# A change to a kernel

A Trainium2 kernel in raw Bass. Each change is traced through the code before it is run; then its result is given, and at the end why.

## The inputs

From the reference program:

~~~python
D_MODEL = 1024
BATCH = 1
SEQ = 1024
DEPTH = 1
DEC_BATCH = 1
DEC_SEQ = 512
PAST_LEN = 128
GRID_W = 64
N_BRANCH = 3
BRANCH_W = D_MODEL // 2
NA_HEAD_DIM = 64
NA_HEADS = BRANCH_W // NA_HEAD_DIM
NA_KH = 8
NA_KW = 16
NA_QC = 16
NA_KB = NA_QC + NA_KW
NA_NCB = GRID_W // NA_QC
DN_HEAD_DIM = 128
DN_HEADS = BRANCH_W // DN_HEAD_DIM
DN_CHUNK = 64
CONV_W = 4
LRU_WIDTH = BRANCH_W
LRU_BLOCKS = 8
LRU_BLOCK_W = LRU_WIDTH // LRU_BLOCKS
LRU_C = 8.0
D_FF = 4 * D_MODEL
SPLIT_SIZES = (3 * BRANCH_W, 3 * BRANCH_W, BRANCH_W, 2 * DN_HEADS, 2 * DN_HEADS, LRU_WIDTH, LRU_WIDTH, N_BRANCH * D_MODEL)
D_IN_PROJ = sum(SPLIT_SIZES)
NORM_EPS = 1e-6
kernel_name = "hybrid_na_gdn_rglru_encoder"
~~~

The reference program's inputs, by name, type and shape:

~~~text
x_prompt: float32 [1, 1024, 1024]
x_sample: float32 [1, 512, 1024]
norm1: float32 [1, 1024]
w_in: float32 [1, 1024, 7696]
na_rpb: float32 [1, 8, 15, 31]
dn_conv_w: float32 [1, 4, 1536]
dn_a_log: float32 [1, 2, 4]
dn_dt_bias: float32 [1, 2, 4]
dn_norm: float32 [1, 128]
lru_conv_w: float32 [1, 4, 512]
lru_conv_b: float32 [1, 512]
lru_w_r: float32 [1, 2, 8, 64, 64]
lru_b_r: float32 [1, 2, 512]
lru_w_i: float32 [1, 2, 8, 64, 64]
lru_b_i: float32 [1, 2, 512]
lru_lam: float32 [1, 2, 512]
w_br: float32 [1, 3, 512, 1024]
w_out: float32 [1, 1024, 1024]
norm2: float32 [1, 1024]
w_mlp1: float32 [1, 1024, 4096]
w_mlp2: float32 [1, 4096, 1024]
norm_f: float32 [1024]
~~~

## The kernel

This version passes the check below. Parts that the changes do not touch are left out, as marked.

~~~python
from contextlib import ExitStack
import concourse.bass as bass
import numpy as np
from concourse import mybir
F32 = mybir.dt.float32
F32R = mybir.dt.float32r
U8 = mybir.dt.uint8
ACT = mybir.ActivationFunctionType
ALU = mybir.AluOpType
AX = mybir.AxisListType
P = 128
D = 1024
KD = D // P
SEG = [(0, 1024), (1024, 512)]
T = 1536
NT = T // P
TB = 512
NTB = T // TB
EPS = 1e-6
BW = 512
CW = 4
# ... lines 22 to 25 left out
NDR = 2 * NA_KH - 1
NDC = 2 * NA_KW - 1
NEG = -1e30
HEADS = 4
# ... lines 30 to 42 left out
class Space:
# ... lines 44 to 52 left out
    def sb(self, name, shape, dt=F32):
        return self.ctx.enter_context(self.nc.sbuf_tensor(f"{self.name}_{name}", [P] + list(shape), dt))
    def over(self, first, second, shape, dt, other):
        with self.nc.sbuf_tensor(f"{self.name}_{first}", [P] + list(shape), dt) as t:
            pass
        return t, self.sb(second, shape, other)
    def ps(self, name, shape):
        return self.ctx.enter_context(self.nc.psum_tensor(f"{self.name}_{name}", [P] + list(shape), F32))
    def sem(self, name):
        self.sems.append(self.nc.alloc_semaphore(name=f"{self.name}_{name}"))
        return self.sems[-1]
# ... lines 64 to 71 left out
        made, cut = s.sem("made"), s.sem("cut")
# ... lines 73 to 81 left out
class Chain:
    def __init__(self, eng, sem, i, per):
        self.eng, self.sem, self.i, self.per, self.n = eng, sem, i, per, 0
    def add(self, ins):
        ins.then_inc(self.sem, 1)
        self.n += 1
        return ins
    def link(self, ins):
        self.add(ins)
        self.wait()
    def wait(self):
        self.eng.wait_ge(self.sem, self.i * self.per + self.n)
    def end(self):
        assert self.n == self.per, self.n
# ... lines 96 to 106 left out
NA_COLS = 2 * NA_KW
# ... lines 108 to 138 left out
PADW = T + 6
# ... lines 140 to 146 left out
def conv_steps(dve, c, out, xpad, cw, bias=None):
# ... lines 148 to 157 left out
def front(nc, sources, gain, w, proj, o_t, conv_w, conv_b, w_r, b_r, w_i, b_i, lam, u_hi, u_lo, ident, ones, rpb, v_mid, near,
          bias_t, g_rows, cols, a_log, dt_bias, dn_w, dn_y):
    CT = BW // P
# ... lines 161 to 194 left out
    with Space(nc, "pj") as s:
# ... lines 196 to 200 left out
        bias = s.sb("bias", [2, 2, CT])
# ... lines 202 to 209 left out
        def placed(shapes):
            with ExitStack() as region:
                return [region.enter_context(nc.sbuf_tensor(f"pj_{name}", [P] + shape, F32)) for name, shape in shapes]
        x, xn, uf, junk = placed([("x", [XR, D]), ("xn", [2, D]), ("uf", [2, KD, P]), ("junk", [D])])
        xpad, xc, gt, ti, a, rt, m, tg, sg, h = placed([("xpad", [PADW])] + [(v, [T]) for v in (
# ... lines 215 to 230 left out
        loaded, gate_in, param_in, stored, zeroed = (s.sem(v) for v in ("loaded", "gate_in", "param_in", "stored", "zeroed"))
# ... lines 232 to 238 left out
        chain, conv_chain, conv_done, gates_mm, params_done, exp_ready, exp_done = (s.sem(v) for v in (
# ... lines 240 to 242 left out
        gelu_sq, gelu_poly, gelu_in, gelu_th, gg_done, sum_done, out_done = (s.sem(v) for v in (
# ... lines 244 to 270 left out
        def _(sp):
# ... lines 272 to 308 left out
            def near_run(ty, c, n, at, frm):
                row = NDR * NA_COLS
# ... lines 311 to 322 left out
            def bias_tables(p):
                if p == 2:
                    sp.wait_ge(shut_made, 1)
                    flat = near.rearrange("n c k -> (n c) k")
# ... lines 327 to 467 left out
        def _(act):
# ... lines 469 to 521 left out
            for p in range(1, NSL + 1):
                if is_gate[p - 1]:
# ... lines 524 to 527 left out
                    act.activation(stage[:, b].rearrange("p (a n) -> p a n", a=NTB), acc[:, b * NTB:(b + 1) * NTB], ACT.Tanh,
                                   scale=0.5).then_inc(ev_tanh, 1)
# ... lines 530 to 682 left out
        def _(dve):
# ... lines 684 to 769 left out
            for p in range(1, NSL + 1):
# ... lines 771 to 799 left out
                if i is not None:
# ... lines 801 to 805 left out
                    dve.sem_inc(conv_done, 1)
# ... lines 807 to 818 left out
                if p == DN0 - 1:
                    dve.wait_ge(dcw_in, 16 * NDU)
                    flat = dcw[:].rearrange("p u j -> p (u j)")
                    dve.tensor_scalar(flat, flat, 0.5, None, ALU.mult).then_inc(dcw_done, 1)
                    dve.wait_ge(dcw_done, 1)
                c = dn(p, 0)
                if c is not None:
# ... lines 826 to 830 left out
                    dc = Chain(dve, dn_chain, c, 2 * CW)
                    conv_steps(dve, dc, yd[:, c % NYB], xq[:, c % 2], dcw[:, c])
                    dve.sem_inc(dn_conv, 1)
# ... lines 834 to 851 left out
                if i is not None:
                    dve.scalar_tensor_tensor(tg[:], tg[:], 1.0, gt[:], ALU.add, ALU.mult).then_inc(gg_done, 1)
                    dve.wait_ge(gelu_th, i + 1)
# ... lines 855 to 871 stand in the diff
    U = NH_PAIR * NA_UNITS
    NBB = 4
    NVG = 8
    KMAX = max(na_keys(g)[1] for g in range(NR // NA_GROUP)) * NA_COLS
# ... lines 876 to 881 left out
    def table(u):
        i, g, j = unit(u)[:3]
        return LOADS.index((i, g, NA_TYPE[j]))
    def group(u):
        i, k = divmod(u, NA_UNITS)
        return (i, k) if u < U and k < NVG else None
# ... lines 888 to 900 stand in the diff
        scored, biased, exped, recip, normed, turned, copied, mixed, out_done, v_turned, v_copied, seen = (s.sem(x) for x in (
            "scored", "biased", "exped", "recip", "normed", "turned", "copied", "mixed", "out_done", "v_turned", "v_copied",
            "seen"))
        mask_chain, mask_work = s.sem("mask_chain"), s.sb("mask_work", [P])
        qt, kt, vt = s.sb("qt", [2, T]), s.sb("kt", [2, T]), s.sb("vt", [2, 2, 2, T // 2])
        bias = s.sb("bias", [NBB, 2, KMAX])
# ... lines 907 to 914 left out
        cut = {"q": NA_GROUP * GRID, "k": 12 * GRID, "v": T // 4}
        @block.sync
        def _(sp):
            def load_qk(i, a):
                for buf, sems, t0, c in ((qt, q_in, 0, cut["q"]), (kt, k_in, NH_PAIR, cut["k"])):
                    sl = slice(c, T) if a else slice(0, c)
                    sp.dma_start(buf[:, i % 2, sl], proj[i + t0, :, sl]).then_inc(sems[a][i % 2], 16)
# ... lines 922 to 925 left out
            def load_bias(n):
# ... lines 927 to 932 left out
                sp.dma_start(bias[:, n % NBB, :, 0:k], src).then_inc(bias_in[n % NBB], 16)
            def store(i, g):
                sp.wait_ge(out_done, i * NA_UNITS + (g + 1) * NA_BLOCKS)
                sl = slice(g * NA_GROUP * GRID, (g + 1) * NA_GROUP * GRID)
                sp.dma_start(o_t[i, :, sl], ot[:, i % 2, sl]).then_inc(stored[i % 2], 16)
# ... lines 938 to 948 left out
            for u in range(U + 4):
                if u == DG_AT:
                    for d in range(2):
                        sp.dma_start(gq[:, 0, d], decay_row(g_rows, 0, d)).then_inc(dg_in, 16)
# ... lines 953 to 973 left out
        def _(pool):
            delta_masks(pool, mask_chain, mask_work, *masks)
            pool.wait_ge(dg_in, 32)
            for n in range(2 * NTB):
                tg, d = divmod(n, 2)
# ... lines 979 to 982 left out
        def _(pe):
# ... lines 984 to 1012 left out
            for u in range(U + 2):
# ... lines 1014 to 1016 left out
                if m >= 0:
# ... lines 1018 to 1020 left out
                    if m >= 2:
                        pe.wait_ge(out_done, m - 1)
# ... lines 1023 to 1032 left out
                if 0 <= m < U:
                    width = unit(m)[-1]
                    for h in range(2):
# ... lines 1036 to 1038 left out
                        for t in range(width // P):
                            last = pe.transpose(ps_t[:, h, t * P:(t + 1) * P], pn[:, m % 2 * 2 + h, t * P:(t + 1) * P], ident[:])
# ... lines 1041 to 1047 stand in the diff
                    n = table(u)
                    dve.wait_ge(bias_in[n % NBB], n // NBB * 16 + 16)
                    dve.wait_ge(scored, u + 1)
                    for h in range(2):
                        if u >= 2:
                            dve.wait_ge(exped, 2 * (u - 2) + h + 1)
                        dve.sem_inc(seen, 1)
# ... lines 1055 to 1068 left out
                if group(u) is not None:
# ... lines 1070 to 1072 left out
                    if i:
                        dve.wait_ge(mixed, u - NA_BLOCKS if rest else u - 2 * NA_BLOCKS + 1)
# ... lines 1075 to 1086 stand in the diff
                    dve.wait_ge(mixed, m + 1)
                    if m % NA_UNITS == 0 and i >= 2:
                        dve.wait_ge(stored[i % 2], 48 * (i // 2))
                    dve.tensor_copy(ot[:, i % 2, g * NA_GROUP * GRID:(g + 1) * NA_GROUP * GRID]
                                    .rearrange("p (r c) -> p r c", c=GRID)[:, :, j * NA_QC:(j + 1) * NA_QC],
                                    ps_o[:, m % 2, 0:P].rearrange("p (r c) -> p r c", c=NA_QC)).then_inc(out_done, 1)
        @block.scalar
        def _(act):
            def delta_decay(e):
                a, j = divmod(e, 4)
                n, q = divmod(a, 2)
# ... lines 1098 to 1106 stand in the diff
                if u < U:
                    width = unit(u)[-1]
                    for h in range(2):
# ... lines 1110 to 1112 left out
                        act.activation(pr[:, u % 2 * 2 + h, 0:width], sc[:, u % 2 * 2 + h, 0:width], ACT.Exp,
                                       bias=nmax[:, 2 * u + h:2 * u + h + 1], scale=-1.0,
                                       accum_out=rsum[:, 2 * u + h:2 * u + h + 1]).then_inc(exped, 1)
                m = u - 1
                if m >= 0:
                    width = unit(m)[-1]
                    for h in range(2):
                        act.wait_ge(turned, 2 * m + h + 1)
                        if m >= 2:
# ... lines 1122 to 1136 stand in the diff
        pool.affine_select(out=tile, in_=tile, compare_op=ALU.is_ge, fill=fill, base=base, pattern=pattern,
                           channel_multiplier=step).then_inc(chain, 1)
    n = 0
    for tile, fill, col, row, base in ((strict[:, 0], -NEG, -1, 1, -1), (strict[:, 1], -NEG, 1, -1, -1),
                                       (incl[:, 0], NEG, 1, -1, 0), (incl[:, 1], NEG, -1, 1, 0)):
        pool.memset(tile, 0.0).then_inc(chain, 1)
        keep(n + 1, tile, [[col, P]], base, row, fill)
        n += 2
    m = BASE
    for d in range(2):
        blocks = work[:].rearrange("p (c two m) -> p c two m", two=2, m=m)[:, :, 1 - d]
        pool.wait_ge(chain, n)
        pool.memset(work[:], 0.0).then_inc(chain, 1)
        pool.wait_ge(chain, n + 1)
        pool.memset(blocks, 1.0).then_inc(chain, 1)
        keep(n + 2, blocks, [[-2 * m, P // (2 * m)], [0, m]], -d * m, 1)
        keep(n + 3, blocks, [[2 * m, P // (2 * m)], [0, m]], m - 1 + d * m, -1)
        pool.wait_ge(chain, n + 4)
        pool.tensor_copy(join[:, d], work[:]).then_inc(chain, 1)
        n += 5
    pool.wait_ge(chain, n)
DCHAINS = [(d, g) for g in range(len(SEG)) for d in range(2)]
STEPS = SEG[0][1] // P
BOTH = SEG[1][1] // P
NG6 = 2 * NTB
ORDER = (0, 3, 4, 5, 1, 2)
GRAMS = (2, 0, 1)
PREP = (4, 5, 0, 1, 3, 2)
NS = 3 * NG6
# ... lines 1166 to 1183 stand in the diff
FIRST_BRANCH = 2
EARLY = BW // P * NTB
def early_piece(early, q):
    qk2, am = early[0:2]
    b = qk2[:, 0] if q < EARLY // 2 else am[:]
    q = q % (EARLY // 2)
    return b.rearrange("p a b n -> p (a b n)")[:, q * TB:(q + 1) * TB]
def early_weights(early):
    return early[2][:, 0].rearrange("p d t -> p (d t)")[:, 2 * T - TB:2 * T]
def strided(buf, at, dims):
    a = buf[:]
    return bass.AP(tensor=a.tensor, offset=a.offset + at, ap=[a.ap[0]] + dims)
def deltanet(nc, proj, dn_y, g_rows, cols, masks, ahead, o_t, norm_w, ident, ones, oz, w_br):
# ... lines 1197 to 1209 stand in the diff
        rb, nb = s.sb("rb", [4, P]), s.sb("nb", [4, P])
        dd0 = kb[:].rearrange("p (a j) n -> p a j n", j=4)
        kd, bv = (kb[:, 2 * NT * x:2 * NT * (x + 1)].rearrange("p (d t) n -> p d t n", d=2) for x in range(2))
        qk2 = s.sb("qk", [2, NG6, 4, P])
        am = s.sb("am", [NG6, 4, P])
        un = s.sb("un", [NG6, 4, P])
        tn = s.sb("tn", [NG6, 4, P])
        ss = s.sb("ss", [4, 4, P])
        work = s.sb("work", [T])
        c1, c2, sol = s.sb("c1", [32, 32]), s.sb("c2", [32, 32]), s.sb("sol", [32, 32])
        part = s.sb("part", [2 * 56])
        nw = s.sb("nw", [1])
        oms, orr, ors = (s.sb(v, [NT]) for v in ("oms", "orr", "ors"))
        ps = s.ps("ps", [8, 4, P])
        early = (qk2, am, gq)
        flat = lambda a: a.rearrange("p a n -> p (a n)")
# ... lines 1226 to 1232 left out
        EGL = {0: 4, 1: 5}
# ... lines 1234 to 1257 left out
        def compact(buf, rows, d):
            return buf[rows, d * NT:(d + 1) * NT].rearrange("p (t j) c -> p t j c", j=4)
        @block.sync
        def _(sp):
            sp.sem_inc(S["stored"], 16)
            sp.dma_start(nw[:], norm_w.rearrange("(p a) -> p a", a=1)).then_inc(S["prm_in"], 16)
# ... lines 1264 to 1270 stand in the diff
                if h >= 2:
                    sp.wait_ge(S["o_mm"], (h - 1) * 24)
                for d in range(2):
                    sp.dma_start(gq[:, h % 2, d], decay_row(g_rows, h, d)).then_inc(S["g_in"], 16)
            def load_z(h):
                sp.dma_start(zt, flat(proj[dsl(h + TILE_Z)].rearrange("a p n -> p a n"))).then_inc(S["z_in"], 16)
            def store(i):
                sp.wait_ge(S["out_done"], i + 1)
                sp.dma_start(flat(o_t[dsl(i + HEADS)].rearrange("a p n -> p a n")), oc[0]).then_inc(S["stored"], 16)
            sp.sem_inc(S["g_in"], 32)
            sp.sem_inc(S["y_in0"], 48)
# ... lines 1282 to 1288 left out
            kb = BW // P
            def load_early(q):
                tb, k = divmod(q, kb)
                sp.dma_start(early_piece(early, q), o_t[FIRST_BRANCH * kb + k, :, tb * TB:(tb + 1) * TB]).then_inc(S["early_in"], 16)
            sp.wait_ge(S["o_mm"], (HEADS - 1) * 24)
# ... lines 1294 to 1299 left out
            sp.wait_ge(S["s_mm"], NS * HEADS)
# ... lines 1301 to 1303 left out
            sp.wait_ge(S["prm_in"], 16)
            sp.wait_ge(S["stored"], 16 * HEADS)
        @block.gpsimd
        def _(pool):
            def masked(out, i, n, mask):
                tg, d = UN[n]
                return pool.tensor_tensor(out, four(gq[:, i % 2, d, tg * TB:(tg + 1) * TB]),
                                          mask[:, d].unsqueeze(1).to_broadcast([P, 4, P]), ALU.add)
            def decayed_queries(i):
                for d in range(2):
# ... lines 1314 to 1320 stand in the diff
                pool.wait_ge(S["wide"], i + 1)
                if i:
                    pool.wait_ge(S["spread"], 2 * i)
                squares = [both, [32, 16], [1, 16]]
                c.link(pool.tensor_copy(strided(sol, 0, squares), strided(c2, 0, squares)))
                c.link(pool.memset(strided(sol, 0, [both, [33, 16]]), 1.0))
# ... lines 1327 to 1342 left out
            for buf in (c1, sol):
                pool.memset(flat(buf[:]), 0.0).then_inc(S["cleared"], 1)
            for buf in (un, tn):
                pool.memset(buf[:].rearrange("p a j n -> p (a j n)"), 0.0).then_inc(S["cleared"], 1)
            pool.wait_ge(S["cleared"], 4)
            pool.sem_inc(S["mask_s"], NG6)
            pool.sem_inc(S["mask_i"], NG6)
# ... lines 1350 to 1364 stand in the diff
                solve(i + 1)
                place(i + 1)
        @block.scalar
        def _(act):
            def out_squares(h):
                act.wait_ge(S["osum"], h + 1)
                act.activation(th[:], oc[0], ACT.Square).then_inc(S["osq"], 1)
# ... lines 1372 to 1397 stand in the diff
                if i:
                    act.wait_ge(S["un0_late"], i * 4)
# ... lines 1400 to 1402 left out
                for q in Q32:
                    act.copy(compact(c1, q, 0), by_direction(am, q, 0)[:, :, :, q]).then_inc(S["cut_a"], 1)
# ... lines 1405 to 1416 left out
            def main(i, more):
# ... lines 1418 to 1422 left out
                for k in range(NS):
# ... lines 1424 to 1428 left out
                    else:
                        for x, y in parts(k // NG6, UN[ORDER[k % NG6]][1]):
# ... lines 1431 to 1433 left out
                        turned(k - T_LAG)
                    if i and k == SQUARES_AT:
# ... lines 1436 to 1443 stand in the diff
                if more:
                    for n in STRICT_LAST:
                        strict_decays(i + 1, n)
                for step in range(STEPS):
# ... lines 1448 to 1454 left out
                    for j, d, t in live_chains(step):
                        act.wait_ge(S["o_mm"], done(i, step, j))
                        if step < BOTH and not last_step(step, j):
                            act.wait_ge(S["st_ev"], kept(i, step, j))
                        act.copy(oc[d][:, t * P:(t + 1) * P], ps[:, o_bank(step, j), 3]).then_inc(S["o_ev"], 1)
                    if more:
                        if step in STRICT_END:
                            strict_decays(i + 1, STRICT_END[step])
                        if step in INCL_END:
                            incl_decays(i + 1, INCL_END[step])
                        if step in EG_IN:
                            row_decays(i + 1, EG_IN.index(step))
                    if step == ZTANH_IN:
                        act.wait_ge(S["z_in"], i * 16 + 16)
                        act.wait_ge(S["onorm"], NTB * i)
# ... lines 1470 to 1478 stand in the diff
            place(0)
            for i in range(HEADS - 1):
                main(i, True)
            main(HEADS - 1, False)
# ... lines 1483 to 1491 stand in the diff
                pe.wait_ge(S["odiag"], h + 1)
                if tb:
                    pe.wait_ge(S["onorm"], NTB * h + tb)
                pe.matmul(flat(ps[:, 3]), ones[:], flat(diag[:, 4 * tb:4 * tb + 4]), start=True, stop=True).then_inc(S["obc"], 1)
            def token_major(i, n):
                if n:
                    pe.wait_ge(S["kt_ev"], i * 12 + 2 * n)
# ... lines 1499 to 1501 left out
                last.then_inc(S["kt_mm"], 1)
            def gram(i, x):
                if x == 0:
                    pe.wait_ge(S[f"y_in{i % 2}"], i // 2 * 48 + 48)
                if x == 2:
                    pe.wait_ge(S["am_done"], i * NG6 + 2)
                    pe.wait_ge(S["qk_done"], i * NG6 + 2)
                tg = GRAMS[x]
# ... lines 1510 to 1513 left out
                last.then_inc(S["gram"], 1)
            def main(i, more):
                if i:
                    pe.wait_ge(S["st_ev"], i * 20)
# ... lines 1518 to 1520 left out
                pe.wait_ge(S["am_done"], i * NG6 + NG6)
                pe.wait_ge(S["qk_done"], i * NG6 + NG6)
                for step in range(NS + T_LAG):
                    if step < NS:
# ... lines 1525 to 1529 left out
                        else:
                            pe.wait_ge(S["u_ev"], i * NS + k - NG6 + 1)
# ... lines 1532 to 1538 left out
                    if U_LAG <= step < NS + U_LAG:
# ... lines 1540 to 1545 left out
                        else:
                            pe.wait_ge(S["t_ev"], i * NTR + k - NG6 + 1)
                        if k >= 2:
                            pe.wait_ge(S["u_ev"], i * NS + k - 1)
                        for j in range(4):
                            for x, y in parts(k // NG6, UN[n][1]):
                                last = pe.matmul(ps[x, 5 + 2 * (k % 2), j, y], tn[x, n, j, x], sbuf_s[k % 4][x, j, y], start=True,
                                                 stop=True, tile_position=(x.start, x.start))
# ... lines 1554 to 1561 stand in the diff
                        k = step - T_LAG
                        n = ORDER[k % NG6]
# ... lines 1564 to 1570 left out
                pe.wait_ge(S["kt_ev"], i * 12 + 12)
                pe.wait_ge(S["t_ev"], i * NTR + NTR)
                if more:
                    pe.wait_ge(S["u_ev"], i * NS + NS - 1)
# ... lines 1575 to 1581 stand in the diff
                        for j, d, t in live:
                            pe.wait_ge(S["st_ev"], kept(i, step - 1, j))
                            if step <= BOTH:
                                pe.wait_ge(S["o_ev"], done(i, step - 1, j))
                            pe.matmul(ps[:, j, 0], y2[:, i % 2, 1, t * P:(t + 1) * P], st[:, j], start=True, stop=True).then_inc(S["ks"], 1)
# ... lines 1587 to 1593 left out
                    for j, d, t in live:
# ... lines 1595 to 1601 left out
                        o = ps[:, o_bank(step, j), 3]
# ... lines 1603 to 1608 stand in the diff
                main(i, True)
            main(HEADS - 1, False)
        @block.vector
        def _(dve):
            def out_sum(h):
# ... lines 1614 to 1620 stand in the diff
            def out_diag(h):
                dve.wait_ge(S["oroot"], h + 1)
                dve.tensor_tensor(diag, ident[:].unsqueeze(1).to_broadcast([P, NT, P]),
                                  ors[:].unsqueeze(2).to_broadcast([P, NT, P]), ALU.mult).then_inc(S["odiag"], 1)
            def out_norm(h, tb):
                dve.wait_ge(S["obc"], NTB * h + tb + 1)
                dve.scalar_tensor_tensor(three(oc[0])[:, tb], three(oc[0])[:, tb], nw[:], flat(ps[:, 3]),
                                         ALU.mult, ALU.mult).then_inc(S["onorm"], 1)
            def out_gate(h):
# ... lines 1630 to 1639 stand in the diff
                dve.wait_ge(S["gram"], i * NTB + GRAMS.index(tg) + 1)
                dve.wait_ge(S["exp_s"], prepared(i, n))
                dve.scalar_tensor_tensor(am[:, n], ps[:, 4 + 2 * (GRAMS.index(tg) % 2)], -1.0, decays, ALU.mult,
                                         ALU.mult).then_inc(S["am_done"], 1)
            def queries(i, n):
                tg = UN[n][0]
                decays = qk2[:, i % 2, n] if i else dd0[:, 2 * n + 1]
                dve.wait_ge(S["gram"], i * NTB + GRAMS.index(tg) + 1)
                dve.wait_ge(S["exp_i"], prepared(i, n))
                dve.tensor_tensor(qk2[:, i % 2, n], ps[:, 5 + 2 * (GRAMS.index(tg) % 2)], decays, ALU.mult).then_inc(S["qk_done"], 1)
            def cut_blocks(i):
                dve.wait_ge(S["am_done"], i * NG6 + NG6)
# ... lines 1652 to 1657 left out
                for q in Q32:
                    dve.transpose(compact(c1, q, 1), by_direction(am, q, 1)[:, :, :, q]).then_inc(S["cut_d"], 1)
# ... lines 1660 to 1680 left out
                    dve.tensor_copy(by_direction(un, q, 0)[:, 1:2, :, q], compact(c1, q, 0)[:, 1:2]).then_inc(S["un0_late"], 1)
# ... lines 1682 to 1694 stand in the diff
                    scores(i, n)
                for n in QK_IN.get(part, ()):
# ... lines 1697 to 1703 stand in the diff
                    dve.wait_ge(S["u_mm"], i * NS + k + 1)
                    dve.sem_inc(S["seen"], 1)
                    if level == 0:
                        last = dve.copy_predicated(un[:, n], join[:, d].unsqueeze(1).to_broadcast([P, 4, P]), ps[:, bank])
# ... lines 1708 to 1714 left out
                    if i:
                        if k == SUM_AT:
                            out_sum(i - 1)
                        if k == MEAN_AT:
                            out_mean(i - 1)
                        if k == DIAG_AT:
                            out_diag(i - 1)
                        if k in NORM_AT:
# ... lines 1723 to 1730 stand in the diff
                    if step:
# ... lines 1732 to 1740 stand in the diff
                    for j, d, t in live:
                        if last_step(step, j):
                            continue
# ... lines 1744 to 1771 stand in the diff
K_READ, K_KEPT = [], []
for _step in range(8):
    for _j, (_d, _g) in enumerate(DCHAINS):
        if _step < SEG[_g][1] // P:
            K_OF[(_step, _j)] = len(K_OF)
            if _step:
# ... lines 1778 to 1784 stand in the diff
        raw = gate[:].rearrange("p a n -> p (a n)")
# ... lines 1786 to 1798 left out
def merge_project(nc, proj, o_t, w_br, w_out, x_tm, under_x, rows, oz, norm_w, ident, ones, shared, w1, w2, gain2, gainf, early):
# ... lines 1800 to 1808 left out
    with Space(nc, "mo") as s:
# ... lines 1810 to 1815 left out
        ps = s.ps("ps", [8, TB])
        w_in = [s.sem(f"w_in{b}") for b in range(3)]
        o_in = [s.sem(f"o_in{b}") for b in range(4)]
        g_in = [s.sem(f"g_in{b}") for b in range(3)]
        x_in = [s.sem(f"x_in{b}") for b in range(NT)]
# ... lines 1821 to 1829 left out
        SPREAD_AT = {3: (0, 1), 4: (2,)}
# ... lines 1831 to 1835 left out
        ROOT_AT = (2, 6)
# ... lines 1837 to 2173 left out
        ps = s.ps("ps", [8, TB])
# ... lines 2175 to 2181 left out
        (squared, meaned, recip, rooted, normed, turned, v_hi_done, v_lo_done, fnormed, stored) = (
            s.sem(x) for x in ("squared", "meaned", "recip", "rooted", "normed", "turned", "v_hi_done", "v_lo_done",
                               "fnormed", "stored"))
# ... lines 2185 to 2437 left out
def trunk(nc, outs, x_prompt, x_sample, norm1, w_in, na_rpb, dn_conv_w, dn_a_log, dn_dt_bias, dn_norm, lru_conv_w,
          lru_conv_b, lru_w_r, lru_b_r, lru_w_i, lru_b_i, lru_lam, w_br, w_out, norm2, w_mlp1, w_mlp2, norm_f):
    with ExitStack() as whole:
# ... lines 2441 to 2449 left out
        ident = whole.enter_context(nc.sbuf_tensor("ident", [P, P], F32))
# ... lines 2451 to 2453 left out
        cols = whole.enter_context(nc.sbuf_tensor("cols", [P, HEADS, 4, NT], F32))
        with ExitStack() as held:
            u_hi = held.enter_context(nc.sbuf_tensor("u_hi", [P, KD, T], F32R))
            u_lo = held.enter_context(nc.sbuf_tensor("u_lo", [P, KD, T], F32R))
            front(nc, rows, norm1[0], w_in[0], proj, o_t, lru_conv_w[0], lru_conv_b[0], lru_w_r[0], lru_b_r[0],
                  lru_w_i[0], lru_b_i[0], lru_lam[0], u_hi, u_lo, ident, ones, na_rpb[0], v_mid, near, bias_t, g_rows, cols, dn_a_log[0], dn_dt_bias[0],
                  dn_conv_w[0], dn_y)
        oz = whole.enter_context(nc.sbuf_tensor("oz", [P, 3, T], F32))
        with ExitStack() as held:
            strict = held.enter_context(nc.sbuf_tensor("strict", [P, 2, P], F32))
# ... lines 2464 to 2470 stand in the diff
            pass
        with ExitStack() as held_all:
            x_tm = held_all.enter_context(nc.sbuf_tensor("x_tm", [P, NT, D], F32))
            held = held_all.enter_context(nc.sbuf_tensor("held", [P, NTB, KD, TB], F32R))
            with nc.sbuf_tensor("m_lo", [P, NTB, KD, TB], F32R) as m_lo:
# ... lines 2476 to 2504 left out
~~~

## The check

Each version is built for the chip and then run in the instruction-level simulator with its race detector on. The run must end, and the outputs must be finite and agree with the reference within bounds. A version can fail by a data race, a semaphore race, a deadlock, NaN or inf, wrong values, a read of memory that it has not written, or a refusal by the build. The simulator fills memory that was never written with NaN and refuses most reads of bytes that still belong to an earlier tile. The race detector takes semaphore waits and drains, with what follows from them, as order. Queue order serves between TensorE's matmuls and transposes, except in the row-tile case below; on another engine it does not order a compute instruction's write after an earlier compute instruction's read, whatever the distance. It also counts as data races, when nothing orders them, two engines on one PSUM bank and 32-partition quadrant, reads included; two matmuls from different row tiles of one tiling mode into one bank and quadrant; and two Pool instructions in which different Q7 cores both read or both write the same 16 partitions, the cores being counted from each operand's start partition. A wait on an engine's compute instruction covers its earlier compute instructions. Most reads of SBUF or PSUM bytes last written under another tensor's name are refused, padding included.

## Change 1, to the kernel above

~~~diff
--- before.py
+++ after.py
@@ -855,17 +855,6 @@
                     dve.wait_ge(gg_done, i + 1)
                     dve.wait_ge(sum_done, i + 1)
                     dve.scalar_tensor_tensor(m[:], m[:], 0.25, tg[:], ALU.mult, ALU.mult).then_inc(out_done, 1)
-def decay_columns(dve, c, cols, col, ncol, cx, gq, lnb, sb):
-    c.link(dve.tensor_copy(col, cols))
-    c.add(dve.tensor_tensor(sb, col[:, 0:2], lnb, ALU.add))
-    c.add(dve.tensor_scalar(ncol, col, -1.0, None, ALU.mult))
-    for d in range(2):
-        g4 = gq[:, d].rearrange("p (t n) -> p t n", n=P)
-        glast = g4[:, :, P - 1] if d == 0 else g4[:, :, 0]
-        c.add(dve.tensor_copy(cx[:, d], col[:, d]))
-        c.add(dve.tensor_tensor(cx[:, 2 + d], glast, col[:, d], ALU.subtract))
-        c.add(dve.tensor_copy(cx[:, 4 + d], glast))
-    c.wait()
 def decay_row(g_rows, h, d):
     return g_rows[bass.ds(h + d * (2 * HEADS + HEADS), 1), :].to_broadcast([P, T])
 def attention(nc, proj, v_mid, bias_t, o_t, ident, masks, dn_y, g_rows, cols, ahead, oz):
@@ -888,13 +877,13 @@
     def groups_to(u):
         return sum(group(x) is not None for x in range(u + 1))
     strict, incl, join = masks
-    y2, gq, kb, col2, ncol2, cx2, lnb, sb2 = ahead
+    y2, gq, kb, gneg, gbeta, cx = ahead
     dd0 = kb[:].rearrange("p (a j) n -> p a j n", j=4)
     DG_AT, DCOL_AT, DY_AT, DEXP_AT = 1, 6, (28, 32, 36), 8
     DEXP = 2 * 2 * NTB * 4
     with Space(nc, "na") as s:
-        dg_in, dy_in, d_cols, d_colexp, d_masked, d_exp, d_chain, d_rates = (s.sem(x) for x in (
-            "dg_in", "dy_in", "d_cols", "d_colexp", "d_masked", "d_exp", "d_chain", "d_rates"))
+        dg_in, dy_in, d_cols, d_masked, d_exp, d_rates = (s.sem(x) for x in (
+            "dg_in", "dy_in", "d_cols", "d_masked", "d_exp", "d_rates"))
         q_in, k_in, v_in = ([[s.sem(f"{x}{a}{b}") for b in range(2)] for a in range(2)] for x in ("q_in", "k_in", "v_in"))
         bias_in = [s.sem(f"bias_in{b}") for b in range(NBB)]
         stored = [s.sem(f"stored{b}") for b in range(2)]
@@ -1041,7 +1030,8 @@
                         last.then_inc(turned, 1)
         @block.vector
         def _(dve):
-            dve.tensor_scalar(lnb[:], cols[:, :, 2:4], 1e-30, None, ALU.max).then_inc(d_rates, 1)
+            dve.tensor_scalar(gbeta[:], cols[:, :, 2:4], 1e-30, None, ALU.max).then_inc(d_rates, 1)
+            dve.tensor_scalar(gneg[:], cols[:, :, 0:2], -1.0, None, ALU.mult).then_inc(d_cols, 1)
             for u in range(U + 2):
                 if u < U:
                     width = unit(u)[-1]
@@ -1075,12 +1065,8 @@
                     dve.tensor_copy(vtm[:, j, 3 * rest:3 * rest + 3], ps_o[:, u % 2, P:4 * P].rearrange("p (t n) -> p t n", n=P)
                                     ).then_inc(v_copied, 1)
                 if u == DCOL_AT:
-                    dve.wait_ge(dg_in, 32)
-                    dc = Chain(dve, d_chain, 0, 9)
                     dve.wait_ge(d_rates, 2)
-                    decay_columns(dve, dc, cols[:, 0], col2[:, 0], ncol2[:, 0], cx2[:, 0], gq[:, 0], lnb[:, 0], sb2[:, 0])
-                    dve.sem_inc(d_cols, 1)
-                    dc.end()
+                    dve.tensor_tensor(gbeta[:], cols[:, :, 0:2], gbeta[:], ALU.add).then_inc(d_cols, 1)
                 m = u - 2
                 if m >= 0:
                     i, g, j = unit(m)[:3]
@@ -1098,9 +1084,9 @@
                 tg, d = divmod(n, 2)
                 t = 4 * tg + j
                 act.wait_ge(d_masked, a + 1)
-                act.activation(dd0[:, a, j], dd0[:, a, j], ACT.Exp, bias=(sb2, ncol2)[q][:, 0, d, t:t + 1],
+                act.activation(dd0[:, a, j], dd0[:, a, j], ACT.Exp, bias=(gbeta, gneg)[q][:, 0, d, t:t + 1],
                                scale=(-1.0, 1.0)[q]).then_inc(d_exp, 1)
-            rates = lnb[:].rearrange("p h d t -> p (h d t)")
+            rates = gbeta[:].rearrange("p h d t -> p (h d t)")
             act.wait_ge(d_rates, 1)
             act.activation(rates, rates, ACT.Ln).then_inc(d_rates, 1)
             for u in range(U + 1):
@@ -1122,15 +1108,12 @@
                             act.wait_ge(mixed, m - 1)
                         act.copy(pt[:, m % 2 * 2 + h, 0:width], ps_t[:, h, 0:width]).then_inc(copied, 1)
                 if u == DEXP_AT:
-                    act.wait_ge(d_cols, 1)
-                    flat = cx2[:, 0].rearrange("p a t -> p (a t)")
-                    act.activation(flat, flat, ACT.Exp).then_inc(d_colexp, 1)
+                    act.wait_ge(d_cols, 2)
                 if DEXP_AT <= u < U:
                     k, span = u - DEXP_AT, U - DEXP_AT
                     for e in range(DEXP * k // span, DEXP * (k + 1) // span):
                         delta_decay(e)
             act.wait_ge(d_exp, DEXP)
-            act.wait_ge(d_colexp, 1)
 def delta_masks(pool, chain, work, strict, incl, join):
     def keep(n, tile, pattern, base, step, fill=0.0):
         pool.wait_ge(chain, n)
@@ -1166,18 +1149,17 @@
 NTR = 2 * NG6
 U_LAG, T_LAG = 2, 4
 Q32 = tuple(slice(32 * q, 32 * q + 32) for q in range(4))
-SUM_AT, SQUARES_AT, LENGTHS_AT, MEAN_AT, ROOT_AT, DIAG_AT = 0, 3, 4, 5, 7, 7
-SPREAD_AT, NORM_AT, GATE_AT = (9, 11, 13), (10, 12, 14), 14
-COLUMNS_AT, CEXP_AT = 1, 9
-TURN_AT = (0, 3, 6, 9, 12, 15)
-TOKEN_AT = ((0, 1), (3, 4), (6, 7), (9, 10), (12, 13), (15, 16))
-INCL_AT = {8: 4, 10: 5, 12: 0, 14: 1}
+SUM_AT, SQUARES_AT, LENGTHS_AT, MEAN_AT, ROOT_AT, DIAG_AT = 0, 2, (3, 4, 5), 6, 8, 8
+SPREAD_AT, NORM_AT, GATE_AT = (10, 12, 14), (11, 13, 15), 15
+TURN_AT = (0, 2, 5, 8, 11, 13)
+TOKEN_AT = ((0, 1), (2, 3), (5, 6), (9, 10), (11, 12), (13, 14))
+INCL_AT = {9: 4, 12: 5, 15: 0}
 STRICT_LAST = (4, 5, 0)
 STRICT_MID = {0: 1, 1: 2}
 STRICT_END = {0: 3}
-INCL_END = {3: 3, 4: 2}
+INCL_END = {1: 1, 3: 3, 4: 2}
 AMAT_IN = {0: (4, 5), 1: (0, 1), 2: (3, 2)}
-QK_IN = {0: (4, 5), 1: (0, 1), 5: (3, 2)}
+QK_IN = {0: (4, 5), 2: (0, 1), 5: (3, 2)}
 CUT_IN, WIDE_IN, ZTANH_IN, ZGATE_IN, SPREAD_IN = 2, 3, 4, 6, 7
 EG_IN = (5, 6)
 SOLVE = 2 + 2 * 14
@@ -1197,13 +1179,13 @@
     strict, incl, join = masks
     UN = [(tg, d) for tg in range(NTB) for d in range(2)]
     with Space(nc, "dn") as s:
-        names = ("y_in0", "y_in1", "z_in", "g_in", "prm_in", "stored", "out_done", "chain",
-                 "kt_mm", "kt_ev", "cols_in", "cexp", "eg", "qd", "gram", "mask_s", "mask_i", "exp_s", "exp_i", "am_done", "qk_done",
+        names = ("y_in0", "y_in1", "z_in", "g_in", "prm_in", "stored", "out_done", "ends", "columns",
+                 "kt_mm", "kt_ev", "cexp", "eg", "qd", "gram", "mask_s", "mask_i", "exp_s", "exp_i", "am_done", "qk_done",
                  "cleared", "cut_a", "cut_d", "wide", "solve", "spread", "un0_d0", "un0_d1", "un0_late", "tn0_act", "tn0_pool",
                  "s_mm", "s_ev", "u_mm", "u_ev", "t_mm", "t_ev", "ks", "r", "new_mm", "new_ev", "o_mm", "o_ev", "st_mm", "st_ev",
                  "osum", "osq", "oss", "omean", "orr", "oroot", "odiag", "obc", "onorm", "zt", "gated", "s0", "blank", "seen", "early_in")
         S = {x: s.sem(x) for x in names}
-        y2, gq, kb, col2, ncol2, cx2, lnb, sb2 = ahead
+        y2, gq, kb, gneg, gbeta, cx = ahead
         with nc.sbuf_tensor("dn_th", [P, T], F32) as th:
             pass
         st = s.sb("st", [4, P])
@@ -1264,7 +1246,7 @@
             def load_y(h):
                 if h >= 2:
                     sp.wait_ge(S["new_mm"], (h - 1) * 24)
-                    sp.wait_ge(S["qd"], (h - 1) * 2)
+                    sp.wait_ge(S["qd"], (h - 1) * NG6)
                 for n in (1, 2, 0):
                     sp.dma_start(y2[:, h % 2, n], dn_y[h, n]).then_inc(S[f"y_in{h % 2}"], 16)
             def load_g(h):
@@ -1314,7 +1296,9 @@
                     pool.wait_ge(S["eg"], i * 2 + d + 1)
                     if d == 0:
                         pool.wait_ge(S[f"y_in{i % 2}"], i // 2 * 48 + 48)
-                    pool.tensor_tensor(gq[:, i % 2, d], gq[:, i % 2, d], y2[:, i % 2, 0], ALU.mult).then_inc(S["qd"], 1)
+                    for tb in range(NTB):
+                        r = slice(tb * TB, (tb + 1) * TB)
+                        pool.tensor_tensor(gq[:, i % 2, d, r], gq[:, i % 2, d, r], y2[:, i % 2, 0, r], ALU.mult).then_inc(S["qd"], 1)
             def solve(i):
                 c = Chain(pool, S["solve"], i, SOLVE)
                 both = [528, 2]
@@ -1350,15 +1334,14 @@
             solve(0)
             place(0)
             for i in range(HEADS):
+                decayed_queries(i)
                 if i + 1 == HEADS:
-                    decayed_queries(i)
                     continue
                 pool.wait_ge(S["g_in"], (i + 1) * 32 + 32)
                 if i:
                     pool.wait_ge(S["o_mm"], i * 24)
                 for n in PREP:
                     masked(qk2[:, (i + 1) % 2, n], i + 1, n, incl).then_inc(S["mask_i"], 1)
-                decayed_queries(i)
                 for k, n in enumerate(ORDER):
                     pool.wait_ge(S["s_mm"], i * NS + 2 * NG6 + k + 1)
                     masked(am[:, n], i + 1, n, strict).then_inc(S["mask_s"], 1)
@@ -1372,26 +1355,21 @@
             def out_root(h):
                 act.wait_ge(S["orr"], h + 1)
                 act.activation(ors[:], orr[:], ACT.Sqrt).then_inc(S["oroot"], 1)
-            def column_exp(i):
-                act.wait_ge(S["cols_in"], i + 1)
-                act.activation(flat(cx2[:, i % 2]), flat(cx2[:, i % 2]), ACT.Exp).then_inc(S["cexp"], 1)
             def exponentials(i, n, buf, bias, sign, done):
                 tg, d = UN[n]
-                act.wait_ge(S["cols_in"], i + 1)
                 for j in range(4):
                     t = 4 * tg + j
-                    last = act.activation(buf[:, j], buf[:, j], ACT.Exp, bias=bias[:, i % 2, d, t:t + 1], scale=sign)
+                    last = act.activation(buf[:, j], buf[:, j], ACT.Exp, bias=bias[:, i, d, t:t + 1], scale=sign)
                 last.then_inc(done, 1)
             def strict_decays(i, n):
                 act.wait_ge(S["mask_s"], i * NG6 + ORDER.index(n) + 1)
-                exponentials(i, n, am[:, n], sb2, -1.0, S["exp_s"])
+                exponentials(i, n, am[:, n], gbeta, -1.0, S["exp_s"])
             def incl_decays(i, n):
                 act.wait_ge(S["mask_i"], prepared(i, n))
-                exponentials(i, n, qk2[:, i % 2, n], ncol2, 1.0, S["exp_i"])
+                exponentials(i, n, qk2[:, i % 2, n], gneg, 1.0, S["exp_i"])
             def row_decays(i, d):
                 act.wait_ge(S["mask_s"], i * NG6 + NG6)
                 act.wait_ge(S["mask_i"], i * NG6 + NG6)
-                act.wait_ge(S["cols_in"], i + 1)
                 act.activation(gq[:, i % 2, d], gq[:, i % 2, d], ACT.Exp).then_inc(S["eg"], 1)
             def cut_blocks(i):
                 act.wait_ge(S["am_done"], i * NG6 + NG6)
@@ -1436,8 +1414,6 @@
                         out_squares(i - 1)
                     if i and k == ROOT_AT:
                         out_root(i - 1)
-                    if k == CEXP_AT and more:
-                        column_exp(i + 1)
                     if k in INCL_AT and more:
                         incl_decays(i + 1, INCL_AT[k])
                 act.wait_ge(S["stored"], i * 16 + 16)
@@ -1470,9 +1446,11 @@
                         act.activation(work[:], zt, ACT.Tanh, scale=0.5).then_inc(S["zt"], 1)
                 if more:
                     place(i + 1)
-            act.sem_inc(S["cexp"], 1)
             act.sem_inc(S["exp_s"], NG6)
             act.sem_inc(S["exp_i"], NG6)
+            act.wait_ge(S["columns"], 5)
+            flat_cx = cx[:].rearrange("p h a t -> p (h a t)")
+            act.activation(flat_cx, flat_cx, ACT.Exp).then_inc(S["cexp"], 1)
             for d in range(2):
                 row_decays(0, d)
             cut_blocks(0)
@@ -1483,9 +1461,9 @@
             act.wait_ge(S["o_ev"], HEADS * 24)
         @block.tensor
         def _(pe):
-            def out_lengths(h):
+            def out_lengths(h, tb):
                 pe.wait_ge(S["osq"], h + 1)
-                for t in range(NT):
+                for t in range(4 * tb, 4 * tb + 4):
                     last = pe.matmul(ps[:, 3, 0, t:t + 1], th[:, t * P:(t + 1) * P], ones[:, 0:1], start=True, stop=True)
                 last.then_inc(S["oss"], 1)
             def out_spread(h, tb):
@@ -1554,8 +1532,8 @@
                         last.then_inc(S["u_mm"], 1)
                         if k in TURN_AT:
                             token_major(i, TURN_AT.index(k))
-                        if i and k == LENGTHS_AT:
-                            out_lengths(i - 1)
+                        if i and k in LENGTHS_AT:
+                            out_lengths(i - 1, LENGTHS_AT.index(k))
                         if i and k in SPREAD_AT:
                             out_spread(i - 1, SPREAD_AT.index(k))
                     if T_LAG <= step < NTR + T_LAG:
@@ -1575,7 +1553,7 @@
                     gram(i + 1, 0)
                 pe.wait_ge(S["u_ev"], i * NS + NS)
                 pe.wait_ge(S["s0"], i + 1)
-                pe.wait_ge(S["qd"], i * 2 + 2)
+                pe.wait_ge(S["qd"], i * NG6 + NG6)
                 for step in range(STEPS):
                     live = live_chains(step)
                     if step:
@@ -1603,6 +1581,10 @@
                         if step:
                             pe.matmul(o, st[:, j], gq[:, i % 2, d, t * P:(t + 1) * P], start=True, stop=False)
                         pe.matmul(o, nb[:, j], qk2[:, i % 2, 2 * (t // 4) + d, t % 4], start=step == 0, stop=True).then_inc(S["o_mm"], 1)
+            pe.wait_ge(S["ends"], 2)
+            for d in range(2):
+                last = pe.matmul(ps[:, 3, d, 0:HEADS * NT], work[:, d * P:(d + 1) * P], cols[:, :, d], start=True, stop=True)
+            last.then_inc(S["ends"], 1)
             for x in range(NTB):
                 gram(0, x)
             for i in range(HEADS - 1):
@@ -1614,7 +1596,7 @@
                 dve.wait_ge(S["o_ev"], h * 24 + 24)
                 dve.tensor_tensor(oc[0], oc[0], oc[1], ALU.add).then_inc(S["osum"], 1)
             def out_mean(h):
-                dve.wait_ge(S["oss"], h + 1)
+                dve.wait_ge(S["oss"], NTB * h + NTB)
                 dve.tensor_scalar(oms[:], ps[:, 3, 0, 0:NT], 1.0 / P, EPS, ALU.mult, ALU.add).then_inc(S["omean"], 1)
                 dve.wait_ge(S["omean"], h + 1)
                 dve.reciprocal(orr[:], oms[:]).then_inc(S["orr"], 1)
@@ -1630,10 +1612,19 @@
                 dve.wait_ge(S["onorm"], NTB * h + NTB)
                 dve.wait_ge(S["gated"], h + 1)
                 dve.scalar_tensor_tensor(oc[0], oc[0], 0.5, zt, ALU.mult, ALU.mult).then_inc(S["out_done"], 1)
-            def columns(i, c):
-                dve.wait_ge(S["g_in"], i * 32 + 32)
-                decay_columns(dve, c, cols[:, i], col2[:, i % 2], ncol2[:, i % 2], cx2[:, i % 2], gq[:, i % 2], lnb[:, i], sb2[:, i % 2])
-                dve.sem_inc(S["cols_in"], 1)
+            def columns():
+                c = Chain(dve, S["columns"], 0, 5)
+                c.add(dve.tensor_copy(cx[:, :, 0:2], cols[:, :, 0:2]))
+                dve.wait_ge(S["ends"], 3)
+                for d in range(2):
+                    ends = ps[:, 3, d, 0:HEADS * NT].rearrange("p (h t) -> p h t", h=HEADS)
+                    c.add(dve.tensor_tensor(cx[:, :, 2 + d], ends, cols[:, :, d], ALU.subtract))
+                    c.add(dve.tensor_copy(cx[:, :, 4 + d], ends))
+                c.end()
+            def rates():
+                dve.wait_ge(S["cexp"], 1)
+                dve.scalar_tensor_tensor(cx[:, :, 0:2], cols[:, :, 2:4], -1.0, cx[:, :, 0:2], ALU.mult, ALU.mult).then_inc(S["columns"], 1)
+                dve.wait_ge(S["columns"], 6)
             def scores(i, n):
                 tg = UN[n][0]
                 decays = am[:, n] if i else dd0[:, 2 * n]
@@ -1682,13 +1673,10 @@
             def token_major(i, n, d):
                 dve.wait_ge(S["kt_mm"], i * 6 + n + 1)
                 tg = n // 2
-                fac = (cx2, col2)[n % 2][:, i % 2, 2 + d, 4 * tg:4 * tg + 4]
+                fac = (cx, cols)[n % 2][:, i, 2 + d, 4 * tg:4 * tg + 4]
                 dve.tensor_tensor((kd, bv)[n % 2][:, d, 4 * tg:4 * tg + 4], ps[:, 2], fac.unsqueeze(2).to_broadcast([P, 4, P]),
                                   ALU.mult).then_inc(S["kt_ev"], 1)
-            def prepare(i, part, c):
-                if part == 0:
-                    dve.wait_ge(S["cexp"], i + 1)
-                    c.link(dve.scalar_tensor_tensor(cx2[:, i % 2, 0:2], col2[:, i % 2, 2:4], -1.0, cx2[:, i % 2, 0:2], ALU.mult, ALU.mult))
+            def prepare(i, part):
                 if part == WIDE_IN:
                     widen(i)
                 for n in AMAT_IN.get(part, ()):
@@ -1697,7 +1685,7 @@
                     queries(i, n)
                 if part == SPREAD_IN:
                     narrow(i)
-            def main(i, more, c, nxt):
+            def main(i, more):
                 for k in range(NS):
                     level, n = k // NG6, ORDER[k % NG6]
                     d, bank = UN[n][1], 5 + 2 * (k % 2)
@@ -1723,8 +1711,6 @@
                             out_norm(i - 1, NORM_AT.index(k))
                         if k == GATE_AT:
                             out_gate(i - 1)
-                    if k == COLUMNS_AT and more:
-                        columns(i + 1, nxt)
                 dve.sem_inc(S["s0"], 1)
                 for step in range(STEPS):
                     live = live_chains(step)
@@ -1732,9 +1718,9 @@
                         for j, d, t in live:
                             dve.wait_ge(S["ks"], read(i, step, j))
                             dve.wait_ge(S["new_mm"], done(i, step - 1, j))
-                            dve.scalar_tensor_tensor(rb[:, j], ps[:, j, 0], cx2[:, i % 2, d, t:t + 1], bv[:, d, t], ALU.mult, ALU.add).then_inc(S["r"], 1)
+                            dve.scalar_tensor_tensor(rb[:, j], ps[:, j, 0], cx[:, i, d, t:t + 1], bv[:, d, t], ALU.mult, ALU.add).then_inc(S["r"], 1)
                     if more:
-                        prepare(i + 1, step, nxt)
+                        prepare(i + 1, step)
                     if step == ZGATE_IN:
                         dve.wait_ge(S["zt"], i + 1)
                         dve.scalar_tensor_tensor(zt, work[:], 1.0, zt, ALU.add, ALU.mult).then_inc(S["gated"], 1)
@@ -1744,28 +1730,29 @@
                         dve.wait_ge(S["st_mm"], kept(i, step, j))
                         dve.wait_ge(S["o_mm"], done(i, step, j))
                         if step:
-                            dve.scalar_tensor_tensor(st[:, j], st[:, j], cx2[:, i % 2, EGL[d], t:t + 1], ps[:, j, 2], ALU.mult, ALU.add).then_inc(S["st_ev"], 1)
+                            dve.scalar_tensor_tensor(st[:, j], st[:, j], cx[:, i, EGL[d], t:t + 1], ps[:, j, 2], ALU.mult, ALU.add).then_inc(S["st_ev"], 1)
                         else:
                             dve.tensor_copy(st[:, j], ps[:, j, 2]).then_inc(S["st_ev"], 1)
                     if more and step == CUT_IN:
                         cut_blocks(i + 1)
                 if more:
                     place(i + 1)
-                c.end()
             dve.wait_ge(S["prm_in"], 16)
-            chains = [Chain(dve, S["chain"], i, K_DN) for i in range(HEADS)]
+            for d, row in ((0, P - 1), (1, 0)):
+                dve.tensor_copy(work[:, d * P:(d + 1) * P], ident[:, row:row + 1].to_broadcast([P, P])).then_inc(S["ends"], 1)
             dve.memset(ps[:, 0:2], 0.0).then_inc(S["blank"], 1)
-            dve.sem_inc(S["chain"], 9)
-            chains[0].n = 9
-            dve.sem_inc(S["cols_in"], 1)
-            for part in range(STEPS):
-                prepare(0, part, chains[0])
-                if part == CUT_IN:
+            for step in range(STEPS):
+                prepare(0, step)
+                if step == 0:
+                    columns()
+                if step == CUT_IN:
                     cut_blocks(0)
+                if step == WIDE_IN:
+                    rates()
             place(0)
             for i in range(HEADS - 1):
-                main(i, True, chains[i], chains[i + 1])
-            main(HEADS - 1, False, chains[HEADS - 1], None)
+                main(i, True)
+            main(HEADS - 1, False)
             dve.wait_ge(S["gated"], HEADS)
     return early
 K_OF = {}
@@ -1778,7 +1765,6 @@
                 K_READ.append((_step, _j))
             if _step < SEG[_g][1] // P - 1:
                 K_KEPT.append((_step, _j))
-K_DN = 1 + 8 + 1
 class MlpViews:
     def __init__(self, held, m_lo, gate, spare, stats):
         self.hi, self.lo = held, m_lo
@@ -2464,7 +2450,7 @@
             incl = held.enter_context(nc.sbuf_tensor("incl", [P, 2, P], F32))
             join = held.enter_context(nc.sbuf_tensor("join", [P, 2, P], U8))
             ahead = [held.enter_context(nc.sbuf_tensor(f"dn_{name}", [P] + shape, F32)) for name, shape in (
-                ("yn", [2, 3, T]), ("gq", [2, 2, T]), ("kb", [4 * NT, P]), ("col", [2, 4, NT]), ("ncol", [2, 4, NT]), ("cx", [2, 6, NT]), ("lnb", [HEADS, 2, NT]), ("sb", [2, 2, NT]))]
+                ("yn", [2, 3, T]), ("gq", [2, 2, T]), ("kb", [4 * NT, P]), ("gneg", [HEADS, 2, NT]), ("gbeta", [HEADS, 2, NT]), ("cx", [HEADS, 6, NT]))]
             attention(nc, proj, v_mid, bias_t, o_t, ident, (strict, incl, join), dn_y, g_rows, cols, ahead, oz)
             early = deltanet(nc, proj, dn_y, g_rows, cols, (strict, incl, join), ahead, o_t, dn_norm[0], ident, ones, oz, w_br[0])
         with nc.sbuf_tensor("under_x", [P, 2 * BW // P, T], F32R) as under_x:
~~~

### Trace

1. Hunks in order.
 - `decay_columns` is removed.
 - `ahead` becomes `y2, gq, kb, gneg, gbeta, cx`. Attention loses `d_colexp` and `d_chain`.
 - Attention DVE: `gbeta` and `gneg` are made for all heads; at u=6 the sum goes into `gbeta`.
 - Attention ACT: biases come from `gbeta`/`gneg`, `d_cols` is awaited at 2, and the `cx2` exponential is gone.
 - Schedule constants move: SQUARES, LENGTHS, MEAN, ROOT, DIAG, SPREAD, NORM, GATE, TURN, TOKEN, INCL, QK_IN.
 - Deltanet semaphores: `ends` and `columns` are new, `cols_in` and `chain` go. `load_y` waits `qd` at (h-1)*NG6.
 - Pool: `qd` comes in thirds, and `decayed_queries(i)` goes first in each iteration.
 - ACT: one `cexp` over `cx`, no `cols_in` waits.
 - PE: lengths in three parts, a selecting matmul into bank 3, `qd` at i*NG6+NG6.
 - DVE: `columns()`, `rates()`, `cx[:, i, ...]`, `cols[:, i, ...]`, selectors in `work`.
 - `K_DN` is removed and the allocations change.

2. Space. Old per-partition bytes: col 384, ncol 384, cx 576, lnb 384, sb 192, in all 1920. New: gneg 4*2*12*4 = 384, gbeta 384, cx 4*6*12*4 = 1152, in all 1920. No growth.

3. Attention values. `gbeta = max(cols[2:4], 1e-30)` takes d_rates to 1. ACT waits 1, writes Ln in place and takes it to 2. At u=6 DVE waits `d_rates` 2 and adds `cols[:, :, 0:2]`, so d_cols goes from 1 (`gneg`) to 2. Could ACT read a half-made bias? At u=8 it does `act.wait_ge(d_cols, 2)`, and both increments are DVE's, so `gneg` and the sum have landed. Index `[:, 0, d, t:t+1]` fits [HEADS,2,NT]. The removed DVE wait on `dg_in` protected a `gq` read that is gone; Pool keeps its own `pool.wait_ge(dg_in, 32)`. The removed `d_colexp` wait guarded `cx2`, now written only in deltanet.

4. The new matmul. DVE writes `work[:, 0:128]` from `ident[:, 127]` and `work[:, 128:256]` from `ident[:, 0]`: ends = 2. PE waits 2, then computes out[m, n] = sum over k of ident[k,row]*cols[k,n] = cols[row,n]. With d=0 that is the last token of each tile and with d=1 the first, the same choice as the old `glast`. Sizes: 4*12 = 48 columns within bank 3. The second `start=True` clears bits of the bank, not the data, as the Trainium skill's PSUM page says, and neither matmul accumulates. The output is written [P, 48] and the moving operand [P, 4, 12]; element counts agree. Both are fp32 with legal memories. Whether the builder asks for equal rank is not shown.

5. Reading it. `columns()` counts 1 + 2*2 = 5, matching `Chain(..., 0, 5)` and `c.end()`. The wait `ends >= 3` needs PE's increment. Each subtraction has one PSUM input. Rows 0:2, 2, 3, 4, 5 of `cx` are all written, so the whole-tensor Exp meets no unwritten bytes. ACT waits columns 5; DVE `rates()` waits cexp 1 and then columns 6, so later DVE reads have a wait after both writers. The result -beta*exp(g) is the old one, and row 4+d matches `EGL`.

6. Can startup lock? ACT increments `exp_s`/`exp_i` before `wait_ge(S["columns"], 5)`. DVE sets ends to 2 before anything that waits on PE. PE takes ends to 3, then runs gram 0 and 1; gram 2 waits am_done 2 and qk_done 2, which `prepare(0, 0)` gives with n=4,5, before `columns()`. `rates()` at step 3 waits only on cexp, which ACT issues right after columns reaches 5. No cycle.

7. Bank 3 and `work` afterwards. Does a later PE write to bank 3 race DVE's reads of the ends? PE main waits `am_done` 6; the last scores are issued by DVE at part 2, after `columns()` at step 0, so the wait covers those reads. ACT's Tanh into `work` comes after columns 5, which follows ends 3, so PE has finished reading the selectors.

8. `qd`. Six increments per head: 2 directions * NTB = 6 = NG6. `load_y(2)` waits 6, PE main(0) waits 6, main(3) waits 24. In-place thirds are disjoint. Write-after-read on `gq`: `row_decays` waits all 6 mask_s and mask_i of the head, and Pool waits `eg`, so Pool's own mask reads are ordered. Moving it first: for i=0 `eg` comes from ACT's prefix, for i=1 from main(0) steps 5 and 6, which need from Pool's loop only work of iteration 0, its masks and its `qd`. No cycle.

9. Lengths chain, i=1. DVE k=0 sum; ACT k=2 square; PE u-index 3, 4, 5 lengths give oss 1, 2, 3; DVE k=6 waits `NTB * h + NTB` = 3. PE reaches u 5 at step 7, before u 6 at step 8. ACT k=8 root waits on DVE k=6, whose u_mm 7 needs PE step 8; that needs t_ev 1, given by ACT's `turned(0)` at k=4, earlier. DVE k=8 diag follows. Spread at 10, 12, 14 and norm at 11, 13, 15: spread 1 at PE k=12 needs onorm from DVE k=11, served by u_mm 12 (step 13). Gate at 15 follows the norm branch in text, and 15 < NS = 18.

10. Does `th` survive until the third length? It overlays the step buffers, whose next writers depend on later PE matmuls, and PE issues those after the lengths; `osq` orders the write.

11. Token turns. PE at (0,2,5,8,11,13), DVE pairs (0,1),(2,3),(5,6),(9,10),(11,12),(13,14). PE turn n needs the previous pair: turn 1 at 2 after DVE 1; turn 3 at 8 after 6; turn 4 at 11 after 10; turn 5 at 13 after 12. DVE never precedes its turn. In head 0 the `kb` overlay is safe: kt_mm follows PE's wait for `qk_done` 6.

12. INCL order. 9:4, 12:5, 15:0, then steps 1:1, 3:3, 4:2 gives 4,5,0,1,3,2, equal to PREP, so `prepared` still names the right increment. Queries (0,1) now at part 2 wait for ACT's step 1, which needs DVE and PE work of step 1 and Pool's masks of the next head. Grams 0 and 2 use banks 4 and 5; bank 7 stays until the next main's `qk_done` wait. ACT at k=9 waits masks that Pool makes after `decayed_queries(i)`, whose `eg` is already posted.

13. Weighing. Removed names could survive in left-out lines, and the matmul's operand ranks differ; neither is shown to fail. The riskiest new access is DVE's read of `ps[:, 3, d, 0:48]`, closed by `dve.wait_ge(S["ends"], 3)`, with later bank writes held behind `am_done`. The forecast is a pass.

Verdict before the run: it passes the check (chance of passing: 85 in 100).

### Result

The version passed the check. It also gave the right result on a Trainium2 chip.

## Why change 1 passed

A near version deadlocked:

~~~text
DeadlockException: Deadlock detected!
simulate(): machine quiescent with 19 timeline(s) still parked — deadlock:
  core 0 I-10363: parked on SemWait { wait: SyncWait { sync_type: semaphore, id: 142, ant_name: Some("dn_o_mm"), wait_mode: sem_ge_imm, wait_value: Some(24), wait_reg: None }, receive_overhead_ns: 0 }
  core 0 I-10415: parked on SemWait { wait: SyncWait { sync_type: semaphore, id: 124, ant_name: Some("dn_wide"), wait_mode: sem_ge_imm, wait_value: Some(1), wait_reg: None }, receive_overhead_ns: 35 }
[cut]
~~~

From that version to this one:

~~~diff
--- before.py
+++ after.py
@@ -1447,9 +1447,9 @@
                 if more:
                     place(i + 1)
+            act.sem_inc(S["exp_s"], NG6)
+            act.sem_inc(S["exp_i"], NG6)
             act.wait_ge(S["columns"], 5)
             flat_cx = cx[:].rearrange("p h a t -> p (h a t)")
             act.activation(flat_cx, flat_cx, ACT.Exp).then_inc(S["cexp"], 1)
-            act.sem_inc(S["exp_s"], NG6)
-            act.sem_inc(S["exp_i"], NG6)
             for d in range(2):
                 row_decays(0, d)
@@ -1614,5 +1614,5 @@
                 dve.scalar_tensor_tensor(oc[0], oc[0], 0.5, zt, ALU.mult, ALU.mult).then_inc(S["out_done"], 1)
             def columns():
-                c = Chain(dve, S["columns"], 0, 6)
+                c = Chain(dve, S["columns"], 0, 5)
                 c.add(dve.tensor_copy(cx[:, :, 0:2], cols[:, :, 0:2]))
                 dve.wait_ge(S["ends"], 3)
@@ -1621,7 +1621,9 @@
                     c.add(dve.tensor_tensor(cx[:, :, 2 + d], ends, cols[:, :, d], ALU.subtract))
                     c.add(dve.tensor_copy(cx[:, :, 4 + d], ends))
+                c.end()
+            def rates():
                 dve.wait_ge(S["cexp"], 1)
-                c.link(dve.scalar_tensor_tensor(cx[:, :, 0:2], cols[:, :, 2:4], -1.0, cx[:, :, 0:2], ALU.mult, ALU.mult))
-                c.end()
+                dve.scalar_tensor_tensor(cx[:, :, 0:2], cols[:, :, 2:4], -1.0, cx[:, :, 0:2], ALU.mult, ALU.mult).then_inc(S["columns"], 1)
+                dve.wait_ge(S["columns"], 6)
             def scores(i, n):
                 tg = UN[n][0]
@@ -1742,8 +1744,10 @@
             for step in range(STEPS):
                 prepare(0, step)
+                if step == 0:
+                    columns()
                 if step == CUT_IN:
                     cut_blocks(0)
                 if step == WIDE_IN:
-                    columns()
+                    rates()
             place(0)
             for i in range(HEADS - 1):
~~~

The easiest place to break was head 0's start, where ACT and DVE each wait for the other. ACT stops at `act.wait_ge(S["columns"], 5)`. DVE's `prepare(0, 0)` comes first and needs `dve.wait_ge(S["exp_s"], prepared(i, n))`. The passing version issues `act.sem_inc(S["exp_s"], NG6)` and the `exp_i` twin before that wait and calls `columns()` straight after `prepare(0, 0)`. `rates()`, the part that needs `cexp`, is left to `WIDE_IN`.

The near version put both increments behind the `columns` wait, and DVE raised `columns` only at `WIDE_IN`. DVE therefore stood in its first `scores` while ACT waited for a count that only DVE could raise.

The message fits: `dn_wide` stays below 1 because `widen(0)` at part 3 is never reached, and the `dn_o_mm` 24 waiter is likely downstream. The list is cut, so the pair itself is not named. Moving only the increments was not run; the late `columns()` would likely still block if `widen(0)` needs ACT's cut blocks, but its waits are left out.

The rule, from the code: an increment must not sit behind a wait whose own increments depend on it.

The trace in hindsight. Step 6 decided it: it names the increments ahead of `wait_ge(S["columns"], 5)`, `columns()` at step 0 and `rates()` at step 3, and finds "No cycle". The near run shows that this order is what matters.

Recounted: 1920 bytes before and after, 5 then 6 on `columns`, 3 on `ends`, 6 `qd` per head and 24 at the last head, `oss` 3 per head.

Step 10 rested partly on left-out lines for the later writers of the bytes under `th`. Steps 4 and 13 left open the operand ranks of the selecting matmul and surviving removed names; the build and the run settle both. The chip run gave the right result as well.

To carry over. When one-time startup work gains a wait between two engines, list in order what each engine posts before its first wait on the other, including bare `sem_inc` credits. Check that no credit the other engine needs first stands behind that wait.
